# A change to a kernel

A Trainium2 kernel in Tile. Each change is traced through the code before it is run; then its result is given, and at the end why.

## The inputs

From the reference program:

~~~python
D_MODEL = 1024
BATCH = 1
SEQ = 1024
DEPTH = 2
GRID_W = 64
CTX_LEN = 256
CHUNK = 128
A_HEADS = 4
A_HEAD_DIM = 128
A_W = A_HEADS * A_HEAD_DIM
B_GROUPS = 4
B_GROUP_DIM = 128
B_W = B_GROUPS * B_GROUP_DIM
AB_IN = 3 * A_W + 2 * B_W
AB_OUT = A_W + B_W
C_HEADS = 16
C_KV_HEADS = 4
C_GROUP = C_HEADS // C_KV_HEADS
C_HEAD_DIM = 64
C_Q_W = C_HEADS * C_HEAD_DIM
C_KV_W = C_KV_HEADS * C_HEAD_DIM
C_IN = 2 * C_Q_W + 2 * C_KV_W
WINDOW = 128
Q_BLOCK = 128
ROPE_BASE = 10000.0
NORM_EPS = 1e-6
NEG_INF = -1e30
N_EVEN = (DEPTH + 1) // 2
N_ODD = DEPTH // 2
kernel_name = 'hybrid_gmlp_fnet_swa_prefix_trunk'
_drawn_inputs = setup_inputs
def setup_inputs(seed: int = 0) -> dict:
    key = jax.random.key(seed)
    ks = jax.random.split(key, 16)
    def nrm(k, shape, s):
        return jax.random.normal(k, shape, jnp.float32) * s
    return {
        'x': nrm(ks[0], (BATCH, SEQ, D_MODEL), 1.0),
        'c': nrm(ks[1], (BATCH, D_MODEL), 1.0),
        'ctx': nrm(ks[2], (BATCH, CTX_LEN, D_MODEL), 1.0),
        'c_ctx': nrm(ks[3], (D_MODEL,), 1.0),
        'norm_g': 1.0 + nrm(ks[4], (DEPTH, D_MODEL), 0.02),
        'ada_w': nrm(ks[5], (DEPTH, D_MODEL, 3 * D_MODEL), 0.5 * D_MODEL ** -0.5),
        'ada_b': nrm(ks[6], (DEPTH, 3 * D_MODEL), 0.02),
        'w_in_ab': nrm(ks[7], (N_EVEN, D_MODEL, AB_IN), D_MODEL ** -0.5),
        'v_norm_g': 1.0 + nrm(ks[8], (N_EVEN, A_W), 0.02),
        'spatial_w': nrm(ks[9], (N_EVEN, A_HEADS, CHUNK, CHUNK), CHUNK ** -0.5),
        'spatial_b': 1.0 + nrm(ks[10], (N_EVEN, A_HEADS, CHUNK), 0.02),
        'w_out_ab': nrm(ks[11], (N_EVEN, AB_OUT, D_MODEL), AB_OUT ** -0.5),
        'w_in_c': nrm(ks[12], (N_ODD, D_MODEL, C_IN), D_MODEL ** -0.5),
        'sink_logit': nrm(ks[13], (N_ODD, C_HEADS), 0.5),
        'w_out_c': nrm(ks[14], (N_ODD, C_Q_W, D_MODEL), C_Q_W ** -0.5),
        'final_g': 1.0 + nrm(ks[15], (D_MODEL,), 0.02),
    }
def setup_inputs(seed=0):
    import zlib
    import numpy as np
    out = dict(_drawn_inputs(seed))
    spreads = {}
    factors = {'ctx': 4.216,
     'norm_g': 8.0,
     'ada_b': 3.01,
     'v_norm_g': 8.0,
     'spatial_b': 8.0,
     'sink_logit': 8.0,
     'final_g': 2.865}
    for name, (base, spread) in spreads.items():
        noise = np.random.default_rng([zlib.crc32(name.encode()), seed]).standard_normal(out[name].shape)
        drawn = base * np.exp(spread * noise) if base else spread * noise
        out[name] = __import__('jax').numpy.asarray(drawn.astype(out[name].dtype))
    for name, factor in factors.items():
        out[name] = (out[name] * factor).astype(out[name].dtype)
    return out
~~~

## The kernel

This version passes the check below. Parts that the changes do not touch are left out, as marked.

~~~python
import heapq
from contextlib import ExitStack
import numpy as np
import concourse.bass as bass
import concourse.bass_isa as bass_isa
import concourse.tile as tile
from concourse import mybir
from concourse.masks import make_identity
F32 = mybir.dt.float32
BF16 = mybir.dt.bfloat16
F32R = mybir.dt.float32r
AF = mybir.ActivationFunctionType
# ... lines 13 to 20 left out
class Em:
# ... lines 22 to 30 left out
    def job(self, gen, t=None):
        def step():
            t = next(gen, None)
            if t is not None:
                self.at(t, step)
        self.at(self.now if t is None else t, step)
    def pop(self):
        t, _, fn = heapq.heappop(self.q)
        self.now = t
        self.T = max(self.T, t)
        fn()
    def wait(self, t):
        while self.q and self.q[0][0] <= max(t, self.T):
# ... lines 44 to 48 left out
    def until(self, cond):
        while not cond():
            self.pop()
        self.now = self.T
    def op(self, e, n, after=0.0):
# ... lines 54 to 59 left out
class K:
    def __init__(self, tc, es, A, out):
        self.tc, self.nc, self.es, self.A, self.out = tc, tc.nc, es, A, out
        self.uid = 0
        self.bl, self.rbs = {}, {}
    def pool(self, name, es=None, **kw):
        return (es or self.es).enter_context(self.tc.tile_pool(name=name, bufs=1, **kw))
    def t(self, pool, shape, dt, tag, bufs=1):
        self.uid += 1
        return pool.tile(list(shape), dt, name=f"{tag}_{self.uid}", tag=tag, bufs=bufs)
    def split(self, src, hi, lo, hi_eng="act", lo_eng="dve"):
        nc = self.nc
        if hi_eng == "act":
            nc.scalar.copy(out=hi, in_=src)
        elif hi_eng == "dve":
            nc.vector.tensor_copy(out=hi, in_=src)
        else:
            nc.gpsimd.tensor_copy(out=hi, in_=src)
        (nc.vector if lo_eng == "dve" else nc.gpsimd).tensor_tensor(
            out=lo, in0=src, in1=f32(hi), op=ALU.subtract)
    def mm3(self, ps, lhi, llo, rhi, rlo, first, last):
        mm = self.nc.tensor.matmul
        mm(ps, lhsT=lhi, rhs=rhi, start=first, stop=False)
        mm(ps, lhsT=lhi, rhs=rlo, start=False, stop=False)
        mm(ps, lhsT=llo, rhs=rhi, start=False, stop=last)
    def setup(self):
        nc, A = self.nc, self.A
        E = mybir.EngineType
        self.e = Em()
        self.rdy = {}
        self.banks = {"mm": 4, "aux": 4}
        self.rawfree, self.yfree, self.rfree, self.wuse = [2, 1, 0], 8, 5, 0
        self.lsrc, self.lraws, self.lsp = [], [], []
        self.es.enter_context(self.tc.manual_schedule(engines={E.PE, E.DVE, E.Activation, E.Pool}))
        self.const = self.pool("const")
        self.esH = [ExitStack() for _ in range(3)]
        self.Hp = [None] * 3
        for c in (1, 0, 2):
            self.Hp[c] = self.pool(f"H{c}", self.esH[c], side=RIGHT, reuse_waits="tile")
# ... lines 99 to 104 stand in the diff
        self.esA = ExitStack()
        self.AD = self.pool("AD", self.esA)
        self.RB = 5
        self.WB = 2
        self.TB = 4
        self.dram = self.pool("dram", space=DRAM)
        self.esP = ExitStack()
        self.ps = self.pool("ps", self.esP, space=PSUM)
        c = self.const
        cst = self.t(c, [128, 80], F32, "cst")
        self.dma(cst, A["cst"], ("cst",))
        self.adab = cst[:, 16:64].rearrange("p (l j) -> p l j", l=2)
        self.ng = cst[:, 64:80].rearrange("p (l j) -> p l j", l=2)
        self.ones = self.t(c, [128, 128], F32, "ones")
        nc.vector.memset(self.ones, 1.0)
        self.crow, self.crowi = zip(*[self.raw_get() for _ in range(2)])
        for i in range(2):
            nc.vector.memset(self.crow[i], 0.0)
        self.ident = self.t(c, [128, 128], F32, "ident")
        make_identity(nc, self.ident)
        self.eps = self.t(c, [128, 1], F32, "eps")
        nc.vector.memset(self.eps, EPS)
        self.ca = self.t(c, [128, 8, 2], F32, "ca")
        nc.scalar.activation(out=self.ca, in_=cst[:, 0:16].rearrange("p (k i) -> p k i", i=2), func=AF.Silu)
# ... lines 129 to 139 left out
        while e.T < 6.9:
# ... lines 141 to 144 left out
    def cond_rows(self):
# ... lines 146 to 161 left out
        self.rawfree += self.crowi
    def dma(self, out, in_, key=None, **kw):
# ... lines 164 to 168 left out
        if key:
            self.rdy[key] = t
        return t
    def have(self, *keys):
        for k in keys:
            while k not in self.rdy:
# ... lines 175 to 183 left out
        if self.banks[tag] == 0:
            self.e.until(lambda: self.banks[tag] > 0)
        self.banks[tag] -= 1
        return self.t(self.ps, [128, 512], F32, tag, 4)
    def unbank(self, tag):
        self.banks[tag] += 1
    def jbank(self, tag):
        while self.banks[tag] == 0:
            yield self.e.now + 0.3
        self.banks[tag] -= 1
        return self.t(self.ps, [128, 512], F32, tag, 4)
    def tt(self):
        return self.t(self.tmp, [128, 512], F32, "t", self.TB)
    def mm3e(self, ps, lhi, llo, rhi, rlo, first, last, n):
        self.mm3(ps, lhi, llo, rhi, rlo, first, last)
        return 3 * max(n / 2400, 0.1)
    def ytile(self, shape=(128, 1280)):
        self.yfree -= 1
        assert self.yfree >= 0
        return self.t(self.Y, shape, F32, "y", 8)
# ... lines 204 to 210 stand in the diff
            src, kind = self.lsrc.pop(0)
            raw, i = self.raw_get()
            t = self.dma(raw, src)
            self.lraws.append((raw, kind, t, i))
            e.at(t, self.wpump)
        while self.lraws:
            raw, kind, t, i = self.lraws[0]
            if t > e.now or (kind == "WS" and self.wuse == 2) or (kind == "R" and self.rfree == 0):
                break
            self.lraws.pop(0)
            if kind == "WS":
                self.wuse += 1
                hi = self.t(self.WS, [128, 1024], F32R, "wh", self.WB)
                lo = self.t(self.WS, [128, 1024], F32R, "wl", self.WB)
            else:
                hi, lo = self.rpair()
            parts = ((0, 512), (512, 1024)) if e.now < 18 else ((0, 1024),)
            for a, b in parts:
                self.split(raw[:, a:b], hi[:, a:b], lo[:, a:b], lo_eng="pool")
                x = e.op("P", b - a, e.op("A", b - a, e.now))
                t = x if a == 0 else t
            self.raw_free(i, e.free["P"] + 0.1)
            self.lsp.append((hi, lo, t))
    def raw_get(self):
        i = self.rawfree.pop()
        return self.t(self.wraw, [128, 1024], F32, f"raw{i}"), i
    def raw_free(self, i, t):
        def f():
            self.rawfree.append(i)
            self.wpump()
        self.e.at(t, f)
    def w_get(self):
        self.e.until(lambda: self.lsp)
        hi, lo, t = self.lsp.pop(0)
        self.e.wait(t)
        return hi, lo
    def w_rel(self):
        self.wuse -= 1
# ... lines 249 to 261 left out
    def ada_pe(self, raw, k, slot):
# ... lines 263 to 269 left out
        self.slots.append(slot)
# ... lines 271 to 279 left out
    def ttrs(self, raw, l, sec, j, pace=0.0):
# ... lines 281 to 285 left out
        for i in range(ncond):
            while pace and e.free["V"] > e.now + 0.2:
# ... lines 288 to 296 left out
    def h_first(self):
        nc, e = self.nc, self.e
        cols, junk = {}, None
        def ttr(k, i):
# ... lines 301 to 307 left out
            if i == 1:
                self.ada_cols(0, 0, cols[k], k, 1)
                self.rdy["sh", k] = e.op("V", 2)
                self.slots.append(self.araw[k][1])
# ... lines 312 to 315 left out
        pr = self.pr[0]
        for k in range(8):
            x = self.xt[0, k]
            b = self.sh[0][:, k, 0:1]
            hi, lo = self.hhi[0][:, k, :], self.hlo[0][:, k, :]
            yield from self.have(("sc", k))
            nc.vector.scalar_tensor_tensor(out=x, in0=x, scalar=self.sc[0][:, k, 0:1], in1=pr, op0=ALU.mult, op1=ALU.mult)
# ... lines 323 to 326 left out
            nc.scalar.activation(out=hi, in_=x, func=AF.Identity, bias=b, scale=1.0)
# ... lines 328 to 332 left out
            nc.vector.scalar_tensor_tensor(out=lo, in0=x, scalar=b, in1=f32(hi), op0=ALU.add, op1=ALU.subtract)
# ... lines 334 to 336 left out
        self.yfree += 4
# ... lines 338 to 341 left out
    def ada_rest(self):
# ... lines 343 to 345 left out
        def fetch():
            if todo and self.rawfree and len(raws) < 1:
                raw, i = self.raw_get()
                l, s, j = todo.pop(0)
                raws.append((raw, i, l, s, j, self.dma(raw, self.A["ada_wT"][l, s * 8 + j])))
        while todo or raws:
# ... lines 352 to 363 left out
    def rcast(self, acc, sq, n, t, tacc, mg=1.0):
# ... lines 365 to 392 left out
        pr = yield from self.jbank("aux")
        for b in range(nb):
            bs = slice(b * 128, b * 128 + 128)
            nc.tensor.matmul(pr[:, bs], lhsT=self.ones, rhs=dg[:, bs], start=True, stop=True)
        e.T += nb * 0.215
        return pr, e.T + 0.1
# ... lines 399 to 402 left out
    def norm0(self, c):
# ... lines 404 to 419 left out
        pr, t = yield from self.rcast(acc, sq, n, t, tp, 0.0 if c == 0 else 1.5)
        self.pr[c] = pr
        self.rdy["r", c] = t
    def h0(self, c):
# ... lines 424 to 430 left out
        pr = self.pr[c][:, :n]
        left = [8]
        def rest(k, stt, t):
            x = self.xt[c, k]
            b, s = (a[0][:, k, i:i + 1] for a in (self.sh, self.sc))
            hi, lo = self.hhi[c][:, k, :], self.hlo[c][:, k, :]
            yield from self.have(("sc", k), ("sh", k))
            yield max(t, e.now)
            if stt:
                nc.scalar.activation(out=hi, in_=x, func=AF.Identity, bias=b, scale=1.0)
                t = e.op("A", n, e.now)
                yield t
                nc.vector.scalar_tensor_tensor(out=lo, in0=x, scalar=b, in1=f32(hi), op0=ALU.add, op1=ALU.subtract)
                self.rdy["h", 0, c, k] = e.op("V", n, t)
            else:
                nc.scalar.activation(out=x, in_=x, func=AF.Identity, bias=b, scale=s)
                nc.scalar.copy(out=hi, in_=x)
                t = e.op("A", 2 * n, e.now)
                nc.gpsimd.tensor_tensor(out=lo, in0=x, in1=f32(hi), op=ALU.subtract)
                self.rdy["h", 0, c, k] = e.op("P", n, t)
            left[0] -= 1
            if left[0] == 0 and c == 2:
                self.yfree += 2
        for k in range(8):
# ... lines 455 to 457 left out
            if stt:
                nc.vector.scalar_tensor_tensor(out=x, in0=x, scalar=self.sc[0][:, k, i:i + 1], in1=pr, op0=ALU.mult, op1=ALU.mult)
            else:
                nc.vector.tensor_tensor(out=x, in0=x, in1=pr, op=ALU.mult)
# ... lines 462 to 464 left out
            e.job(rest(k, stt, t))
            yield t - 0.1
    STT = (None, (0, 2, 4, 6), ())
    def start(self):
        nc, A, e = self.nc, self.A, self.e
# ... lines 470 to 481 left out
        self.slots = list(range(8))
# ... lines 483 to 486 left out
        def a_dma(sec, k):
# ... lines 488 to 490 left out
            if sec:
                e.job(self.ada_pe(raw, k, i))
            else:
                self.araw[k] = raw, i
        def w_dma(src, kind):
            self.lsrc.append((src, kind))
# ... lines 497 to 499 left out
        wx = [(A["w1ii"][1, :, 2 * i:2 * i + 2, :].rearrange("p a n -> p (a n)"), "R") for i in range(4)]
        rawf = lambda: self.rawfree and len(self.lraws) < 2
# ... lines 502 to 507 left out
        wi = [(A["w1i"][j], "WS") for j in range(12)]
        dl += [(rawf, w_dma, wi[j]) for j in range(2)]
        dl += [(yes, x_dma, (1, k)) for k in range(8)]
        dl += [(lambda: "xc" in self.rdy, x_dma, (2, k)) for k in range(8)]
        def pump():
            while dl and dl[0][0]():
# ... lines 514 to 520 left out
        self.pr = {}
        e.job(self.cond_rows())
        for c in range(3):
            e.job(self.norm0(c))
            e.job(self.h0(c) if c else self.h_first())
        while ("h", 0, 0, 0) not in self.rdy or e.T < self.rdy["h", 0, 0, 0]:
# ... lines 527 to 531 left out
        for k in range(8):
            if k % 2 == 0:
                wx.append(self.w_get())
# ... lines 535 to 542 left out
        for j in range(2):
            self.ya.append(self.ytile())
            self.gemm_i(self.w01[j], 0, 0, self.put_u(j))
        for b in range(4, 8):
            p = self.bank("mm")
            for k in range(8):
                self.need(("h", 0, 1, k))
                self.xmm(p, b, k, wx)
            self.put_x(b, p)
        pss = [self.bank("mm") for _ in range(2)]
        for k in range(8):
            self.need(("h", 0, 2, k))
            for b in range(2):
                self.xmm(pss[b], 8 + b, k, wx)
                if k == 7:
                    self.put_x(8 + b, pss[b])
            if k % 2:
                self.rfree += 1
                self.tables()
        self.es0.close()
        self.rdy["xb"] = max(e.free["A"], e.free["V"]) + 0.1
        self.lsrc += wi[2:8] + [(A["w1ii"][0, :, 2 * i:2 * i + 2, :].rearrange("p a n -> p (a n)"), "R") for i in range(4)]
        self.lsrc += wi[8:12] + [(A["w1o"][j % 8], "WS") for j in range(16)] + [(A["w2i"][2 + i], "WS") for i in range(6)]
    def xmm(self, p, b, k, w):
        c = b // 4
        bs = slice((b % 4) * 128, (b % 4) * 128 + 128)
        hi, lo = w[k // 2]
        ws = slice((k % 2) * 512, (k % 2) * 512 + 512)
        self.e.pe(self.mm3e(p, self.hhi[c][:, k, bs], self.hlo[c][:, k, bs], hi[:, ws], lo[:, ws], k == 0, k == 7, 512))
    def put_x(self, b, p):
        nc, e = self.nc, self.e
        for g in range(4):
            (nc.scalar.copy if g % 2 == 0 else nc.vector.tensor_copy)(out=self.xb[g][:, b, :], in_=p[:, g * 128:(g + 1) * 128])
            e.op("AV"[g % 2], 128, e.T + 0.1)
        self.unbank("mm")
    def put_u(self, j):
        def f(p, c):
            o, n = CH[c]
            self.nc.scalar.copy(out=self.ya[j][:, o:o + n], in_=p[:, :n])
            self.e.op("A", n, self.e.T + 0.1)
            self.unbank("mm")
        return f
    def gemm_i(self, w, l, c, evac):
        n = CH[c][1]
        ps = self.bank("mm")
        for k in range(8):
            self.need(("h", l, c, k))
            ks = slice(k * 128, k * 128 + 128)
            self.e.pe(self.mm3e(ps[:, :n], w[0][:, ks], w[1][:, ks], self.hhi[c][:, k, :], self.hlo[c][:, k, :],
                                k == 0, k == 7, n))
        evac(ps, c)
    def tables(self):
        if not hasattr(self, "tabs"):
            self.tabs = []
            self.tsrc = [("tO0", 1024), ("tE", 1028), ("tO1", 1024), ("t2", 256)]
        while self.tsrc and self.rfree > 0:
            key, n = self.tsrc.pop(0)
            pr = self.rpair()
            for i in range(2):
                self.nc.gpsimd.dma_start(out=pr[i][:, :n], in_=self.A[key][i])
            self.tabs.append(pr)
            t = self.e.op("P", 500, self.e.now)
            self.rdy["tab", key] = t + 3.5
    def fft(self, g):
        nc, e = self.nc, self.e
        LF = self.LF
        tO0, tE, tO1, t2 = self.tabs
        tO = (tO0, tO1)
        x = self.xb[g]
        ADD, SUB = ALU.add, ALU.subtract
        def vtt(out, a, b, op, n, after=0.0):
            nc.vector.tensor_tensor(out=out, in0=a, in1=b, op=op)
            return e.op("V", n, after)
        te = self.tt().rearrange("p (a n) -> p a n", a=4)
        vtt(te, x[:, 0:4, :], x[:, 4:8, :], ADD, 512, e.now)
        t = vtt(x[:, 4:8, :], x[:, 0:4, :], x[:, 4:8, :], SUB, 512)
        yield e.now + 0.6
        vtt(x[:, 0:2, :], te[:, 0:2, :], te[:, 2:4, :], ADD, 256)
# ... lines 621 to 635 left out
        self.yfree += 1
        fg = self.ytile()
        self.f.append(fg)
        ab = self.rpair()
        abv = [a[:, 0:1028].rearrange("p (a n) -> p a n", a=2) for a in ab]
        for a in abv:
            nc.vector.memset(f32(a[:, :, 513:514]), 0.0)
        def ev(*parts):
            for src, o, n in parts:
                nc.scalar.copy(out=abv[0][:, :, o:o + n], in_=src)
                t = e.op("A", 2 * n, e.T + 0.1)
            yield t
            for src, o, n in parts:
                nc.vector.tensor_tensor(out=abv[1][:, :, o:o + n], in0=src, in1=f32(abv[0][:, :, o:o + n]), op=SUB)
                self.unbank("aux")
                t = e.op("V", 2 * n, t)
            return t
        v2 = lambda p, n: p[:, 0:2 * n].rearrange("p (a n) -> p a n", a=2)
        for k in ("tO0", "tO1"):
            yield from self.have(("tab", k))
        yield tl[4]
        pO = yield from self.jbank("aux")
        for s in range(4):
            hi, lo = tO[s // 2]
            cs = slice((s % 2) * 512, (s % 2) * 512 + 512)
            e.T += self.mm3e(pO, xh[:, 4 + s, :], xl[:, 4 + s, :], hi[:, cs], lo[:, cs], s == 0, s == 3, 512)
        if g == 3:
            self.rfree += 2
            e.at(e.T, self.wpump)
        tO_ = yield from ev((v2(pO, 256), 0, 256))
        yield from self.have(("tab", "tE"))
        yield tl[0]
        pE = yield from self.jbank("aux")
        for s in range(2):
            cs = slice(s * 258, s * 258 + 258)
            e.T += self.mm3e(pE[:, 0:258], xh[:, s, :], xl[:, s, :], tE[0][:, cs], tE[1][:, cs], s == 0, s == 1, 258)
        pF = yield from self.jbank("aux")
        for s in range(2):
            cs = slice(516 + s * 256, 516 + s * 256 + 256)
            e.T += self.mm3e(pF[:, 0:256], xh[:, 2 + s, :], xl[:, 2 + s, :], tE[0][:, cs], tE[1][:, cs], s == 0, s == 1, 256)
        tE_ = yield from ev((v2(pE, 129), 256, 129), (v2(pF, 128), 385, 128))
        yield tl[8]
        pC = yield from self.jbank("aux")
        for s in range(2):
            cs = slice(s * 258, s * 258 + 258)
            e.T += self.mm3e(pC[:, 0:258], xh[:, 8 + s, :], xl[:, 8 + s, :], tE[0][:, cs], tE[1][:, cs], s == 0, s == 1, 258)
        if g == 3:
            self.rfree += 1
            e.at(e.T, self.wpump)
# ... lines 685 to 714 left out
        self.rfree += 1
        yield tC
        yield from stage2(abc, 0, 130, [(0, 129, fg[:, 1024:1153], SUB), (1, 127, fg[:, 1279:1152:-1], ADD)])
        if g == 3:
            self.rfree += 1
# ... lines 720 to 768 left out
    def put_g(self, y, key):
        nc, e = self.nc, self.e
        def f(p, c):
# ... lines 772 to 776 left out
            def mul():
                ys = y[:, o:o + n]
                nc.vector.tensor_tensor(out=ys, in0=ys, in1=s[:, :n], op=ALU.mult)
                self.rdy["g", key, c] = e.op("V", n, t)
            e.at(t, mul)
        return f
    def ysplit(self, c, deps=True):
        nc, e = self.nc, self.e
        o, n = CH[c]
        for i in range(4):
            if c == 0:
                while self.rfree == 0:
                    yield e.now + 0.5
                pr = self.rpair()
            for j in range(2):
# ... lines 792 to 795 left out
                if c == 0:
                    hi, lo = (a[:, j * 512:j * 512 + n] for a in pr)
                else:
                    hi, lo = self.hhi[c][:, k, :], self.hlo[c][:, k, :]
                while e.free["V"] > e.now + 0.5:
                    yield e.free["V"] - 0.2
                y = self.ys[k][:, o:o + n]
                self.split(y, hi, lo, lo_eng="dve")
                self.yhl[c, k] = hi, lo
# ... lines 805 to 807 left out
    def layer0(self):
        nc, A, e = self.nc, self.A, self.e
        es1 = ExitStack()
        self.LF = self.pool("LF", es1, reuse_waits="tile")
        e.job(self.ffts(), self.rdy["xb"])
        e.job(self.ada_rest())
        for j in range(4):
            if j < 2:
                w = self.w01[j]
            else:
                w = self.w_get()
                e.until(lambda: self.yfree > 0)
                self.ya.append(self.ytile())
# ... lines 821 to 826 left out
                self.gemm_i(w, 0, c, self.put_g(self.ya[j], j))
            self.w_rel()
        self.need("fft")
        es1.close()
        self.ys = self.ya + self.f
        es1 = ExitStack()
        self.L0 = self.pool("L0", es1, reuse_waits="tile")
        self.sbb = self.t(self.L0, [128, 512], F32, "sbb")
        self.dma(self.sbb, A["s_b"].broadcast_to([128, 512]))
        self.vg = self.t(self.L0, [128, 4], F32, "vg")
        self.dma(self.vg, A["v_g"])
        self.sw = self.t(self.L0, [128, 512], F32, "sw")
        self.dma(self.sw, A["s_wT"], "sw")
        wv = [self.w_get()]
        for b in range(10):
            p = self.bank("mm")
            for k in range(8):
                if k // 2 == len(wv):
                    wv.append(self.w_get())
                self.xmm(p, b, k, wv)
            e.job(self.ln(b, p))
        self.rfree += 4
        self.yhl = {}
        e.job(self.ysplit(0))
        for j in range(4):
            w = self.w_get()
            for c in range(3):
                self.gemm_i(w, 0, c, self.put_g(self.f[j], 4 + j))
            self.w_rel()
        e.until(lambda: ("ln", 9) in self.rdy)
        es1.close()
        dum = self.t(self.const, [128, 1], F32, "dum2")
        nc.scalar.activation(out=dum, in_=self.eps, func=AF.Sqrt)
        e.op("A", 1500)
# ... lines 861 to 870 stand in the diff
            e.job(self.ysplit(c), e.T + 3.0)
        self.xrs = {}
        self.xq = [(0, j) for j in range(8)] + [(1, j) for j in range(8)]
        self.xr_free = 2
        self.xr_pump()
        for g in (0, 1):
            for j in range(8):
                w = self.w_get()
                for c in ((0,), (1, 2))[g]:
                    n = CH[c][1]
                    p = self.bank("mm")
                    for k in range(8):
                        self.need(("y", c, k))
                        ks = slice(k * 128, k * 128 + 128)
# ... lines 885 to 890 stand in the diff
        while self.xq and self.xr_free > 0:
            self.xr_free -= 1
            g, j = self.xq.pop(0)
            xr = self.t(self.OP, [128, 768], F32, "xr", 2)
            o, n = ((0, 512), (512, 768))[g]
            self.dma(xr[:, :n], self.A["xT"][:, j, o:o + n])
            self.xrs[g, j] = xr
    def out_evac(self, g, c, j, p):
        nc, e = self.nc, self.e
        o, n = CH[c]
        ci = 1 if c == 2 else 0
        xr = self.xrs[g, j][:, (0, 0, 512)[c]:(0, 0, 512)[c] + n]
        x1 = self.ys[j][:, o:o + n]
        nc.vector.scalar_tensor_tensor(out=x1, in0=p[:, :n], scalar=self.gt[0][:, j, ci:ci + 1], in1=xr,
                                       op0=ALU.mult, op1=ALU.add)
        t = e.op("V", n, e.T + 0.1)
        self.unbank("mm")
        if c != 1:
# ... lines 909 to 913 left out
        acc = self.oacc[c]
        if j == 0:
            nc.scalar.activation(out=acc, in_=x1, func=AF.Square)
            e.op("A", n, t)
            return
        def square():
            sq = self.tt()[:, :n]
            nc.scalar.activation(out=sq, in_=x1, func=AF.Square)
            t1 = e.op("A", n, t)
            if j < 7:
                nc.gpsimd.tensor_tensor(out=acc, in0=acc, in1=sq, op=ALU.add)
                e.op("P", n, t1)
            else:
                e.job(self.fin(c, acc, sq, t1, e.free["P"] + 0.1))
        e.at(t, square)
    def fin(self, c, acc, sq, t, tacc):
        nc, e = self.nc, self.e
        o, n = CH[c]
# ... lines 932 to 937 stand in the diff
            xn = self.tt()[:, :n]
            b = self.sh[1][:, k, i:i + 1]
            nc.vector.scalar_tensor_tensor(out=xn, in0=self.ys[k][:, o:o + n], scalar=self.sc[1][:, k, i:i + 1],
                                           in1=pr[:, :n], op0=ALU.mult, op1=ALU.mult)
            t = e.op("V", n, t)
            yield t
            hi = self.hhi[c][:, k, :]
            nc.scalar.activation(out=hi, in_=xn, func=AF.Identity, bias=b, scale=1.0)
            t = e.op("A", n, t)
            yield t
            nc.vector.scalar_tensor_tensor(out=self.hlo[c][:, k, :], in0=xn, scalar=b, in1=f32(hi),
                                           op0=ALU.add, op1=ALU.subtract)
            self.rdy["h", 1, c, k] = t = e.op("V", n, t)
            if c > 0:
                yield t + self.FP
        self.unbank("aux")
        self.rdy["fin", c] = e.now
    FP = 1.5
    def rope(self, p, rt, scale, then, pool):
        nc, e = self.nc, self.e
        x = self.t(pool, [128, 512], F32, "rx", 2)
        nc.scalar.mul(out=x, in_=p, mul=scale)
        self.unbank("mm")
        t = e.op("A", 512, e.T + 0.1)
        yield t
        sw = self.tt()
        nc.vector.stream_shuffle(out=sw, in_=x, mask=[i ^ 16 for i in range(32)])
        e.op("V", 512, t)
        yield from self.have(("rt", id(rt)))
        t = e.now
        nc.gpsimd.tensor_tensor(out=x, in0=x, in1=rt[:, 0, :], op=ALU.mult)
        tp = e.op("P", 650, t)
        nc.vector.tensor_tensor(out=sw, in0=sw, in1=rt[:, 1, :], op=ALU.mult)
        t = e.op("V", 512, t)
        yield max(t, tp)
        nc.vector.tensor_tensor(out=x, in0=x, in1=sw, op=ALU.add)
        yield from then(x, e.op("V", 512, e.now), sw)
# ... lines 975 to 977 left out
    def layer1(self):
        nc, A, e = self.nc, self.A, self.e
# ... lines 980 to 989 left out
        self.rd = [self.t(self.dram, [16, 128], F32, f"rd{n}") for n in range(8)]
        self.lsrc += [(A["w2i"][t], "WS") for t in (0, 8, 1, 9)]
        self.lsrc += [(A["w2v"][:, 4 * i:4 * i + 4, :].rearrange("p a n -> p (a n)"), "WS") for i in range(2)]
        self.lsrc += [(A["w2i"][10 + i], "WS") for i in range(8)] + [(A["w2i"][2], "WS")]
        def put_q(i):
            def put(x, t, sw):
                yield t
                self.split(x, sw.bitcast(F32R), x.bitcast(F32R), lo_eng="pool")
                t = e.op("P", 512, e.op("A", 512, t))
                yield t
                self.q_store(i, 0, sw, x)
                self.rdy["q", i] = t
                e.dma(512 * 512)
                e.dma(512 * 512)
            return put
        def gemm_q(i, evac):
            w = self.w_get()
# ... lines 1007 to 1013 stand in the diff
        self.esO.close()
        self.esA.close()
        self.esY.close()
        G1 = self.pool("L1", reuse_waits="tile")
        self.G = self.t(G1, [128, 8, 1024], F32, "G")
# ... lines 1019 to 1032 stand in the diff
                for ee in range(2):
                    a, b = slice(64 * ee, 64 * ee + 64), slice(64 - 64 * ee, 128 - 64 * ee)
                    kj = self.kk[2 * t + ee]
                    nc.scalar.copy(out=kj[a, o:o + n], in_=x[a, :n])
                    nc.vector.tensor_tensor(out=kj[b, o:o + n], in0=x[a, :n], in1=f32(kj[a, o:o + n]), op=ALU.subtract)
                    tx = e.op("V", n, e.op("A", n, tx))
                yield tx
            return f
        def ctx_k(t, p):
            x = self.tt()
            nc.scalar.copy(out=x[:, :256], in_=p[:, :256])
            self.unbank("mm")
            yield from put_k(t, 2)(x, e.op("A", 256, e.T + 0.1))
        for t in range(2):
            w = self.w_get()
# ... lines 1048 to 1054 stand in the diff
            for h in range(2):
                if len(wv) == h:
                    wv.append(self.w_get())
                hi, lo = wv[h]
                for p, b in zip(pss, bl):
                    c = b // 4
                    bs = slice((b % 4) * 128, (b % 4) * 128 + 128)
                    for k in range(4 * h, 4 * h + 4):
                        ws = slice((k % 4) * 256, (k % 4) * 256 + 256)
                        e.pe(self.mm3e(p[:, :256], self.hhi[c][:, k, bs], self.hlo[c][:, k, bs], hi[:, ws], lo[:, ws], k == 0, k == 7, 256))
                    if h == 0:
                        continue
                    src = p[:, 0:256].rearrange("p (j d) -> p j d", j=4)
                    vh = self.V[:, b, :, 0:64]
                    nc.scalar.copy(out=vh, in_=src)
                    nc.vector.tensor_tensor(out=self.V[:, b, :, 64:128], in0=src, in1=f32(vh), op=ALU.subtract)
                    e.op("V", 256, e.op("A", 256, e.T + 0.1))
                    self.unbank("mm")
# ... lines 1073 to 1088 left out
        while e.q:
# ... lines 1090 to 1093 left out
        self.esP.close()
        self.attention()
    def mm_steps(self, ps, n, w, rhs):
        for k in range(8):
            ks = slice(k * 128, k * 128 + 128)
            for i, (a, b) in enumerate(((0, 0), (0, 1), (1, 0))):
                self.nc.tensor.matmul(ps[:, :n], lhsT=w[a][:, ks], rhs=rhs[k][b], start=k == 0 and i == 0, stop=k == 7 and i == 2)
                self.du = 0.231 * n / 512
                yield
    def attention(self):
        nc, A = self.nc, self.A
        E = mybir.EngineType
        esT = ExitStack()
        self.AT = self.pool("AT", esT, reuse_waits="tile")
        self.ps = self.pool("ps2", space=PSUM, reuse_waits="tile")
        self.MMB = 2
        for tag, b in (("pt", 2), ("O", 1)):
            for _ in range(b):
# ... lines 1112 to 1118 stand in the diff
        CH[:] = [(0, 512), (512, 512)]
        U = self.U
        self.fill, self.dq, self.dq2, self.sq, self.sq2, self.credit = [], [], [], [], [], 0.0
        self.wsrc = [A["w2i"][2 + i] for i in range(1, 16)] + [A["w2o"][j % 8] for j in range(22)]
        self.WT, self.wn = None, 0
        self.gth = self.t(self.const, [128, 8], F32, "gth")
        nc.vector.tensor_scalar(out=self.gth, in0=self.gt[1][:, :, 0], scalar1=0.5, scalar2=None, op0=ALU.mult)
        self.raws, self.rawi, self.done7 = [], 0, set()
        self.w_dma()
        self.fill += [self.gen_q(), self.gen_g()]
        self.F(1.0)
        self.F(self.PRO[0])
        for pr in range(2):
            U[0].S(pr)
            for e in range(2):
                U[0].ttr(pr, e)
            self.F(self.PRO[1 + pr])
            for e in range(2):
                U[0].exp(pr, e)
            if pr == 0:
# ... lines 1139 to 1143 left out
        for i, u in enumerate(U):
            if i == self.SPLIT:
                self.drain()
                self.esH[1].close()
                self.OP = self.pool("YS", side=RIGHT, reuse_waits="tile")
                self.acc = [self.t(self.OP, [128, n], F32, f"oacc{c}") for c, (_, n) in enumerate(CH)]
                self.rhs = {}
                self.y_split(0)
                self.fill.append(self.gen_out())
# ... lines 1153 to 1155 left out
            for _, _, fn in sorted(self.period(U, i, nf), key=lambda x: x[:2]):
                fn()
        while self.fill:
            self.F(1.0)
        while self.dq:
            self.pop(self.dq)
        while self.dq2:
# ... lines 1163 to 1168 left out
    def tail(self):
# ... lines 1170 to 1172 left out
        while self.sq2:
# ... lines 1174 to 1182 left out
        for j in (6, 7, 0, 1, 2, 3, 4, 5):
            xr = self.xr.pop(0)
            self.xr_next()
            T.append((j, xr, self.t(self.ps, [128, 512], F32, "mm", self.MMB)))
# ... lines 1187 to 1193 left out
            for n, ((i, xr, p), k) in enumerate(steps):
# ... lines 1195 to 1198 left out
                if k == 7 and i < 5:
                    self.dq.append(lambda i=i, p=p, xr=xr: self.t_evac(i, p, xr, acc, i == 6))
# ... lines 1201 to 1207 left out
                if k == 7 and i > 5:
                    self.dq.append(lambda i=i, p=p, xr=xr: self.t_evac(i, p, xr, acc, i == 6))
        while fin:
            if next(fin[0], 0) == 0:
                fin.pop(0)
        while self.dq:
# ... lines 1214 to 1229 left out
    def final(self, o, n, acc, ro, last=None):
# ... lines 1231 to 1252 left out
        r = self.t(self.const, [128, 4], F32, f"rl{o}")
# ... lines 1254 to 1267 left out
        pr = self.R3[:, ro:ro + n]
        for b in range(nb):
            bs = slice(b * 128, b * 128 + 128)
            nc.tensor.matmul(pr[:, bs], lhsT=self.ones, rhs=dg[:, bs], start=True, stop=True)
        if last:
            rb = self.t(self.WT, [128, 256], F32, "rlast")
            nc.scalar.copy(out=rb, in_=pr)
        yield 1
        if o == 0:
            for k in range(8):
                ot = self.t(self.WT, [128, 512], F32, "ot", 8)
                nc.vector.scalar_tensor_tensor(out=ot, in0=self.G[:, k, o:o + n], scalar=self.fg[:, k:k + 1], in1=pr,
# ... lines 1280 to 1284 left out
        for k in range(8):
            if last and k in (1, 4):
                nc.gpsimd.tensor_tensor(out=ot[:, k, :], in0=self.G[:, k, o:o + n], in1=rb, op=ALU.mult)
            else:
                nc.vector.tensor_tensor(out=ot[:, k, :], in0=self.G[:, k, o:o + n], in1=pr, op=ALU.mult)
# ... lines 1290 to 1293 left out
    def F(self, x):
        self.credit += x
        while self.fill and self.credit > 0:
# ... lines 1297 to 1304 left out
    def drain(self):
        while self.fill:
# ... lines 1307 to 1309 left out
        while self.dq:
            self.pop(self.dq)
        while self.dq2:
            self.pop(self.dq2)
        self.credit = 0.0
    def w_dma(self):
        while len(self.raws) < 2 and self.wsrc:
# ... lines 1317 to 1319 left out
            self.raws.append(raw)
    def w_split(self):
        if self.raws and len(self.wready) < 2 and (self.WT or self.wn < 31):
            raw = self.raws.pop(0)
            pool, tg, nb = (self.WT, "x", 2) if self.wn >= 31 else (self.AT, "3", 1) if self.wn % 3 == 1 else (self.WS, "", 2)
            self.wn += 1
            hi, lo = (self.t(pool, [128, 1024], F32R, x + tg, nb) for x in ("wh", "wl"))
            self.split(raw, hi, lo, lo_eng="pool")
            self.wready.append((hi, lo))
            self.w_dma()
    def w_next(self):
        while len(self.dq) > 1:
# ... lines 1332 to 1336 left out
    def gen_q(self):
        h1 = [(self.hhi[1][:, k, :], self.hlo[1][:, k, :]) for k in range(8)]
        for i in range(8):
# ... lines 1340 to 1342 left out
            self.dq.append(lambda p=p, i=i: self.q_evac(p, i))
    def q_evac(self, p, i):
# ... lines 1345 to 1347 left out
        def shuffle():
            nc.vector.stream_shuffle(out=sw, in_=x, mask=[i ^ 16 for i in range(32)])
            nc.gpsimd.tensor_tensor(out=x, in0=x, in1=self.rt[1][:, 0, :], op=ALU.mult)
        def add():
            nc.vector.tensor_tensor(out=sw, in0=sw, in1=self.rt[1][:, 1, :], op=ALU.mult)
# ... lines 1353 to 1355 left out
    def gen_g(self):
        h1 = [(self.hhi[1][:, k, :], self.hlo[1][:, k, :]) for k in range(8)]
        for i in range(8):
# ... lines 1359 to 1361 left out
            self.dq.append(lambda p=p, i=i: self.g_evac(p, i))
    def g_evac(self, p, i):
        t = self.t(self.tmp, [128, 512], F32, "t", self.TB)
        self.nc.scalar.activation(out=t, in_=p, func=AF.Tanh, scale=0.5)
        self.dq2.append(lambda: self.nc.vector.scalar_tensor_tensor(
            out=self.G[:, i, 512:1024], in0=t, scalar=1.0, in1=p, op0=ALU.add, op1=ALU.mult))
    def y_split(self, c, ks=range(8)):
        o, n = CH[c]
        for k in ks:
            self.rhs[c, k] = hl = tuple(self.t(self.OP, [128, 512], F32R, f"y{x}{k}") for x in "hl")
            for q, hs in ((self.sq, slice(0, 256 if c else 512)), (self.sq2, slice(256, 512)))[:1 + c]:
                q.append((c, k, hs, lambda k=k, hs=hs, hl=hl: self.split(
# ... lines 1374 to 1380 left out
    def need_y(self, c, hs, k):
        while any(x[:2] == (c, k) and x[2].start == hs.start for x in self.sq + self.sq2):
            self.pop_y()
    def xr_next(self):
        if self.xrl:
            j, o, hs = self.xrl.pop(0)
            xr = self.t(self.OP, [128, 512], F32, "xr", 2)
            self.nc.sync.dma_start(out=xr[:, hs], in_=self.x1d[:, j, o + hs.start:o + hs.stop])
            self.xr.append(xr)
    def gen_out(self):
# ... lines 1391 to 1395 left out
        for c in range(2):
            hs = slice(0, 256 if c else 512)
            o, n = CH[c][0], hs.stop
            for j in range(8):
# ... lines 1400 to 1415 left out
                self.dq.append(lambda a=(c, j, p, xr, hs): self.o_evac(*a))
    def o_evac(self, c, j, p, xr, hs):
# ... lines 1418 to 1432 left out
        self.dq2.append(square)
    def period(self, U, i, nf):
# ... lines 1435 to 1439 left out
        def at(t, fn, *args):
            ev.append((t, len(ev), lambda: fn(*args)))
# ... lines 1442 to 1495 left out
    def block_a(self, n):
# ... lines 1497 to 1499 left out
        rt = self.t(self.AT, [16, 128], F32, "rt", 1)
        nc.scalar.copy(out=rt, in_=p[0:16, 0:128])
        nc.sync.dma_start(out=self.rd[n], in_=rt)
    def block_r(self, n):
        rb = self.rbs[n] = self.t(self.AT, [128, 8, 128], F32, "rb", 1)
# ... lines 1505 to 1526 left out
class Unit:
# ... lines 1528 to 1543 left out
    def S(self, pr):
# ... lines 1545 to 1547 left out
        for e, o_, t0, nn in ((0, 512 - W, self.b0 * 128, W), (1, 1024, self.b0 * 128, W), (0, 512, 1024, 256), (1, 768, 1024, 256)):
            hs = slice((2 * pr + e) * 128, (2 * pr + e) * 128 + 128)
            nc.tensor.matmul(S[:, o_:o_ + nn], lhsT=self.qh[:, hs], rhs=kk[:, t0:t0 + nn], start=True, stop=False)
            nc.tensor.matmul(S[:, o_:o_ + nn], lhsT=self.ql[:, hs], rhs=kk[:, t0:t0 + nn], start=False, stop=True)
    def ttr(self, pr, e):
# ... lines 1553 to 1556 left out
        if pr == 0 and e == 0:
            self.P = {}
            if j == 0:
                k.bl[n] = [k.t(k.AT, [128, w], F32, tg, 2) for tg, w in (("rinv", 16), ("osum", 1024), ("m", 32))]
                k.bl[n][1] = k.bl[n][1].rearrange("p (a q) -> p a q", a=8)
            self.rinv, self.osum, self.m = k.bl[n]
        if e == 0:
            self.P[pr] = k.t(k.AT, [128, 2, 640], F32, "P", 4)
        h = 4 * j + 2 * pr + e
        so = (512 - W, 768)[e]
        nc.vector.tensor_tensor_reduce(out=self.P[pr][:, e, :T], in0=k.S[:, so:so + T], in1=k.mask[:, m],
                                       scale=-1.0, scalar=k.nsink[:, h:h + 1], op0=ALU.add, op1=ALU.min,
                                       accum_out=self.m[:, h:h + 1])
    def exp(self, pr, e):
        T = self.W + 256
        h = 4 * self.j + 2 * pr + e
        P = self.P[pr][:, e, :T]
        self.K.nc.scalar.activation(out=P, in_=P, func=AF.Exp, bias=self.m[:, h:h + 1], scale=-1.0,
                                    accum_out=self.m[:, 16 + h:17 + h])
    def denom(self, part):
        k, nc = self.K, self.K.nc
        a, b = (4 * self.j, 4 * self.j + 4) if self.n == 7 else (0, 16)
        if part == 0:
            self.es = k.t(k.AT, [128, 16], F32, "es", 3)
# ... lines 1581 to 1594 left out
    def ph(self, ci):
        k = self.K
        self.hl[ci] = (k.t(k.AT, [128, 512], F32R, "ph", 3), k.t(k.AT, [128, 512], F32R, "pl", 3))
        k.nc.scalar.copy(out=self.hl[ci][0], in_=self.pt[ci])
    def pl(self, ci):
        hi, lo = self.hl[ci]
        self.K.nc.vector.tensor_tensor(out=lo, in0=self.pt.pop(ci), in1=f32(hi), op=ALU.subtract)
# ... lines 1602 to 1622 left out
def _hl(a):
# ... lines 1624 to 1626 left out
    hi = r.astype(np.uint32).view(np.float32)
    return np.stack([hi, a - hi])
def consts():
    C = {}
# ... lines 1631 to 1653 left out
    C["rope"] = np.stack([np.tile(np.concatenate(t, 0), (2, 1)) for t in (cs, sn)]).astype(np.float32)
    q, kk = np.arange(128)[:, None], np.arange(128)[None, :]
    L = np.where(kk >= q, 0.0, -1e30)
    R = np.where(kk <= q, 0.0, -1e30)
    Z = np.zeros((128, 128))
    C["mask"] = np.concatenate([Z, Z, L, Z, R, Z, Z, L, Z, Z, Z, R], 1).astype(np.float32)
    C["t2"] = _hl(np.concatenate([np.cos(a), np.sin(a)], 1) / np.sqrt(1024 * 128))
    return C
def host(inp):
# ... lines 1663 to 1677 left out
    wi = np.concatenate([w[:, 0:512], w[:, 1024:1536], w[:, 2048:2560]], 1)
    H["w1i"] = ac(wi.reshape(8, 128, 12, 128).transpose(2, 1, 0, 3).reshape(12, 128, 1024))
    wii = np.stack([w[:, 512:1024], w[:, 1536:2048]])
    H["w1ii"] = ac(wii.reshape(2, 8, 128, 512).transpose(0, 2, 1, 3))
# ... lines 1682 to 1686 left out
    wi = np.concatenate([w[:, 1024:1280], w[:, 0:1024], w[:, 1536:2560]], 1)
    H["w2i"] = ac(wi.reshape(8, 128, 18, 128).transpose(2, 1, 0, 3).reshape(18, 128, 1024))
# ... lines 1689 to 1693 left out
def kernel(**inputs):
# ... lines 1695 to 1701 left out
    for name, a in arrays.items():
        aps[name] = nc.dram_tensor(f"in_{name}_dram", a.shape, _mybir.dt.from_np(a.dtype), kind="ExternalInput").ap()
    out = nc.dram_tensor("out_0_dram", (128, 8, 1024), _mybir.dt.float32, kind="ExternalOutput").ap()
# ... lines 1705 to 1714 left out
~~~

## The check

Each version is built for the chip and then run in the instruction-level simulator with its race detector on. The run must end, and the outputs must be finite and agree with the reference within bounds. A version can fail by a data race, a semaphore race, a deadlock, NaN or inf, wrong values, a read of memory that it has not written, or a refusal by the build. The simulator fills memory that was never written with NaN and refuses most reads of bytes that still belong to an earlier tile. Tile gives a tile its slot at its first write; tiles of one tag take their slots in the order in which the code first writes them, while other ready work may be reordered; a deadlock over slots is found when the kernel is built.

## Change 1, to the kernel above

~~~diff
--- before.py
+++ after.py
@@ -99,6 +99,8 @@
         self.wraw = self.pool("wrawp")
         self.tmp = self.pool("tmp")
         self.WS = self.pool("WS")
+        self.RT = self.pool("RT")
+        self.rn = {"rh": 0, "rl": 0}
         self.esY = ExitStack()
         self.Y = self.pool("Y", self.esY)
         self.R = self.pool("R", self.esY)
@@ -204,7 +206,14 @@
     def rpair(self):
         self.rfree -= 1
         assert self.rfree >= 0
-        return [self.t(self.R, [128, 1032], F32R, tg, self.RB) for tg in ("rh", "rl")]
+        return [self.rtile(tg, F32R) for tg in ("rh", "rl")]
+    def rtile(self, tg, dt):
+        n = self.rn[tg]
+        self.rn[tg] += 1
+        if n % self.RB == self.RX:
+            return self.t(self.RT, [128, 1032], dt, tg)
+        return self.t(self.R, [128, 1032], dt, tg, self.RB - 1)
+    RX = 0
     def wpump(self):
         e = self.e
         while self.lsrc and self.rawfree and len(self.lraws) < 2:
@@ -861,10 +870,11 @@
         self.x1d = self.t(self.dram, [128, 8, 1280], F32, "x1d")
         self.esO = ExitStack()
         self.OP = self.pool("OP", self.esO, reuse_waits="tile")
-        oa = self.t(self.R, [128, 1032], F32, "rl", self.RB)
+        assert self.rn["rh"] % self.RB == self.RX
+        oa = self.rtile("rl", F32)
         self.oacc = [oa[:, 0:512], oa[:, 512:1024], self.t(self.OP, [128, 256], F32, "oacc2")]
-        self.rt0 = self.t(self.R, [128, 1032], F32, "rh", self.RB)[:, :1024].rearrange("p (a t) -> p a t", a=2)
-        self.rope_dma(self.rt0, 0)
+        self.rt = [self.rope_tile("rh")]
+        self.rope_dma(self.rt[0], 0)
         for c in range(3):
             self.new_h(c)
         for c in (1, 2):
@@ -885,6 +895,8 @@
                         e.pe(self.mm3e(p[:, :n], w[0][:, ks], w[1][:, ks], *self.yhl[c, k], k == 0, k == 7, n))
                     self.out_evac(g, c, j, p)
                 self.w_rel()
+    def rope_tile(self, tg):
+        return self.t(self.RT, [128, 1032], F32, tg)[:, :1024].rearrange("p (a t) -> p a t", a=2)
     def rope_dma(self, rt, c):
         self.dma(rt, self.A["rope"][:, :, c * 512:(c + 1) * 512].rearrange("a p t -> p a t"), ("rt", id(rt)))
     def xr_pump(self):
@@ -932,6 +944,9 @@
         i = 1 if c == 2 else 0
         pr, t = yield from self.rcast(acc, sq, n, t, tacc)
         yield t
+        if c == 1:
+            self.rt.append(self.rope_tile("rl"))
+            self.rope_dma(self.rt[1], 1)
         if c > 0:
             self.new_h(c)
         for k in range(8):
@@ -1007,7 +1022,7 @@
             self.gemm_i(w, 1, 0, lambda p, c: evac(p))
             self.w_rel()
         for i in range(5):
-            gemm_q(i, lambda p: e.job(self.rope(p, self.rt0, 0.125, put_q(i), self.OP)))
+            gemm_q(i, lambda p: e.job(self.rope(p, self.rt[0], 0.125, put_q(i), self.OP)))
         q5 = []
         gemm_q(5, q5.append)
         e.until(lambda: all(k in self.rdy for k in (("fin", 0), ("fin", 1), ("fin", 2), ("q", 4), "ada")))
@@ -1019,14 +1034,9 @@
         self.V = self.t(G1, [128, 10, 4, 128], F32R, "V")
         self.kk = [self.t(G1, [128, 1280], F32R, f"kk{j}") for j in range(4)]
         es = ExitStack()
-        rt1 = self.t(G1, [128, 2, 512], F32, "rope1")
         self.QL = G1
         R1 = self.pool("R1", es, reuse_waits="tile")
-        rt0 = self.t(R1, [128, 2, 512], F32, "rope0b")
-        self.rt = [rt0, rt1]
-        for c in range(2):
-            self.rope_dma(self.rt[c], c)
-        e.job(self.rope(q5[0], rt0, 0.125, put_q(5), R1))
+        e.job(self.rope(q5[0], self.rt[0], 0.125, put_q(5), R1))
         def put_k(t, c):
             o, n = CH[c]
             def f(x, tx, sw=None):
@@ -1048,7 +1058,7 @@
             for c in range(3):
                 self.gemm_i(w, 1, c, lambda p, c: e.job(self.rope(p, self.rt[c], 1.0, put_k(t, c), R1) if c < 2 else ctx_k(t, p)))
             self.w_rel()
-            gemm_q(6 + t, lambda p: e.job(self.rope(p, rt0, 0.125, put_q(6 + t), R1)))
+            gemm_q(6 + t, lambda p: e.job(self.rope(p, self.rt[0], 0.125, put_q(6 + t), R1)))
         wv = [self.w_get()]
         for bl in (range(4), range(4, 6), range(6, 10)):
             pss = [self.bank("mm") for _ in bl]
@@ -1112,7 +1122,7 @@
                 self.t(self.ps, [128, 512], F32, tag, b)
         self.S = self.t(self.ps, [128, 1536], F32, "S")
         self.AUX = ("mm", 2)
-        self.mask = self.t(self.AT, [128, 1536], BF16, "mask")
+        self.mask = self.t(self.RT, [128, 2064], BF16, "rh")[:, :1536]
         nc.gpsimd.dma_start(out=self.mask, in_=A["mask"])
         self.nsink = self.t(self.AT, [128, 16], F32, "nsink")
         nc.vector.tensor_scalar(out=self.nsink, in0=self.sink, scalar1=-1.0, scalar2=None, op0=ALU.mult)
~~~

### Trace

1. Hunks in order.
 - Setup adds pool `RT` (outside `esY`) and counters `rn`.
 - `rpair` goes through `rtile`: tile n of tags `rh` and `rl` goes to the one `RT` slot when `n % 5 == 0`, else to `R`, now 4 slots per tag.
 - Layer 0's end gains an assert; `oa` comes from `rtile("rl")` and rope half 0 from `RT` tag `rh`.
 - `rope_tile` is new. `fin(1)` writes rope half 1 into `RT` tag `rl`.
 - The query ropes read `self.rt[0]`; `rope1` and `rope0b` go away with their DMAs.
 - The mask becomes a bf16 `[128, 2064]` tile on `RT` tag `rh`, sliced to 1536.

2. Space. Before, `R` held 5 slots of 1032*4 = 4128 bytes for each of two tags. After, `R` holds 4 and `RT` 1, so the sum is unchanged in the early phase. Later, `RT` stays after `esY.close()`: two slots, 8256 bytes. Against that, `rope1` (4096 bytes) and `rope0b` (4096) vanish from `L1` and `R1`, and the mask (3072) vanishes from `AT`. Growth is nearly nil and a full total cannot be formed.

3. Does the end-of-layer assert hold? Printed `rpair` calls:
 - 4 for `wx`, through `wpump` kind "R": n = 0..3.
 - 4 in `tables()`.
 - One `ab = self.rpair()` in each of four `fft(g)` runs.
 - 4 for `w1ii[0]`.
 - 4 in `ysplit(0)`.
 The sum is 20, and 20 % 5 = 0 = `RX`. The assert passes on the printed lines, and `oa` is n = 20 in `RT`. The `ysplit(0)` pairs 16..19 all sit in `R`, so the four live y pairs fill exactly its four slots.

4. First trips of the slot split. n = 0 (`wx[0]`) takes `RT`; n = 1, 2, 3 take three `R` slots; `rfree` goes 5 to 1. By k = 1 of the context chunk, `tO0` is n = 4, in `R`'s fourth slot, and `tE` is n = 5, in `RT`. Its slot belonged to `wx[0]`, whose last matmul is k = 1 of block 9, already emitted. So that DMA waits on an earlier PE instruction only, and it can proceed.

5. The next trips. k = 3 gives `tO1`, n = 6, in the slot left by `wx[1]`. k = 5 gives `t2`, n = 7, in the slot of `wx[2]`. k = 7 raises `rfree` to 1 with `tsrc` empty. State: `R` holds 4, 6, 7 with one slot free; `RT` holds 5, which is `tE`.

6. Which tiles follow? `fft(0)` takes `ab` as n = 8, in `R`'s last free slot, so `rfree` is 0. It is returned by the `self.rfree += 1` printed before the context `stage2`. `fft(1)` takes n = 9, which reuses that slot. Could an "R" weight from `wpump` slip in first? The "R" entries sit behind six "WS" entries, `wi[2:8]`, and are taken only with `rfree > 0`. The calls that free room for them are the `g == 3` lines `self.rfree += 2` and `e.at(e.T, self.wpump)`. An earlier intrusion would take the single pair the transform needs, and `rpair` asserts on that. The order 8, 9, 10, 11 for the four `ab` pairs is what the printed lines give.

7. The middle trip, `fft(2)`: `ab` is n = 10, and 10 % 5 = 0, so both of its tiles are asked of `RT`. Is the `RT` slot free? It holds n = 5, `tE`. The count `rfree` is 1 at this point because n = 9 came back, but the free slot is in `R`, not in `RT`. The counter no longer describes the slot that is asked for.

8. How long does `tE` live? Every run unpacks `tO0, tE, tO1, t2 = self.tabs` and reads `tE[0][:, cs]` and `tE[1][:, cs]` in the `pE`, `pF` and `pC` loops. Its return is the `if g == 3: self.rfree += 1` after the `pC` loop. So matmuls of g = 2 and g = 3 still read n = 5, and they are emitted after the first write of n = 10.

9. That first write is `nc.vector.memset(f32(a[:, :, 513:514]), 0.0)` over `ab`. It needs the release of `tE`, which depends on all accessors of `tE`, the g = 3 matmuls among them. Those matmuls need `xh` and `xl` of g = 3, derived through `vtt` work such as `vtt(te, x[:, 0:4, :], ...)` on the Vector queue. The schedule is manual for PE, DVE, Activation and Pool, so later Vector work stands behind the memset. Even inside g = 2, the results of the `pE` and `pF` matmuls are evacuated into `abv[0]` and `abv[1]`, the tile that has no slot. The chain closes on itself: memset waits for tE's release, which waits for g = 3 PE reads, which wait for Vector work behind the memset.

10. Was this present before? With one pool of five slots, n = 10 needed any free slot, and the one n = 9 gave back served. The split removes that freedom; it is a new cycle.

11. Could unseen lines shift the residues? Lines 470 to 507 and 685 to 714 are left out and could hold more `rpair` calls. The four tables and the four `ab` pairs are consecutive, and all tables live into g = 3. Only a residue that sends no `ab` pair to a slot that a table holds keeps the tables clear, and that would need extra pairs before the tables. The printed `rfree` returns show no such pairs, and the count 20 agrees with the assert.

12. Remaining places.
 - `rope_tile("rl")` in `fin(1)` follows the `rcast` that takes acc of chunk 1, and `oacc[0]` is finished by the earlier chunk 0 job; the Tile release orders its DMA.
 - The mask takes `rh` after `rt[0]`'s last rope reads in layer 1, before `attention()`. It is a gpsimd DMA, and the Trainium skill's DMA page allows a cast only there. 1536 of 2064 elements are written and used.
 - `self.rt[1]` is appended in `fin(1)`, and the `until` on `("fin", 1)` precedes its first use in layer 1; key `("rt", id(rt))` is set by the same `rope_dma`.
 None of these adds a fault.

13. Weighing. The late changes look sound. The slot split should fail much earlier, in the third transform: tile 10 is bound to the single `RT` slot while `tE` holds it until the fourth. It does not depend on timing once the order is as printed. The forecast is a cyclic wait over slots, found at build; the doubt lies in left-out `rpair` calls.

Verdict before the run: it deadlocks (chance of passing: 14 in 100).

### Result

The version deadlocked.

~~~text
DeadlockException: Deadlock detected!
Tile raw2_260_1576 (needed by I-1577, InstDMACopy from kernel.py::166) is waiting for a slot of tag 'raw2' of pool 'wrawp' (bufs=1); all of that tag's slots are held by raw2_182_1161.
Tile raw1_291_1756 (needed by I-1757, InstDMACopy from kernel.py::166) is waiting for a slot of tag 'raw1' of pool 'wrawp' (bufs=1); all of that tag's slots are held by raw1_215_1328.
Tile rh_221_1361 (needed by I-1363, InstMemset from kernel.py::651) is waiting for a slot of tag 'rh' of pool 'RT' (bufs=1); all of that tag's slots are held by rh_139_905.
Tile raw0_234_1441 (needed by I-1442, InstDMACopy from kernel.py::166) is waiting for a slot of tag 'raw0' of pool 'wrawp' (bufs=1); all of that tag's slots are held by raw0_224_1373.
If the tiles on a line above must be live at the same time, raise bufs= for their tag or give some of them another tag.
  line 1715, in kernel: with _tile.TileContext(nc) as tc:
~~~

## Trying a fix

Steps 7 to 9 found it: I-1363, the `memset` at 651, needs rh_221_1361, tile 10, on `RT`, held by rh_139_905, tile 5, `tE`. The three raw lines follow. `RT` must take only pairs whose predecessor there is finished: 0, 5, 14, 20.

~~~diff
--- before.py
+++ after.py
@@ -211,8 +211,8 @@
         n = self.rn[tg]
         self.rn[tg] += 1
-        if n % self.RB == self.RX:
+        if n in self.RX:
             return self.t(self.RT, [128, 1032], dt, tg)
         return self.t(self.R, [128, 1032], dt, tg, self.RB - 1)
-    RX = 0
+    RX = (0, 5, 14, 20)
     def wpump(self):
         e = self.e
@@ -871,5 +871,5 @@
         self.esO = ExitStack()
         self.OP = self.pool("OP", self.esO, reuse_waits="tile")
-        assert self.rn["rh"] % self.RB == self.RX
+        assert self.rn["rh"] == self.RX[-1]
         oa = self.rtile("rl", F32)
         self.oacc = [oa[:, 0:512], oa[:, 512:1024], self.t(self.OP, [128, 256], F32, "oacc2")]
~~~

Tiles 8 to 11 now share the `R` slot left by tile 3. Tiles 12 and 13 follow tO0 and tO1, 14 follows `tE` on `RT`, 15 follows the last `ab` or `t2`, 16 to 19 fill `R`, and `oa` follows 14. The assert becomes exact, so a left-out pair would show. Remaining risks are that count and some 1088 more bytes beside `AT`; the order looks forced by `rfree`, so passing is likely. Chance of passing: 84 in 100.

The patched version passed the check.

The patch cures the fault for the check: `RT` no longer gets an `ab` pair while `tE` is read, so the cycle is gone. The patched version was not run on a chip. The passed assert bears out 20 pairs; the order rests partly on left-out lines. "`RT` must take only pairs" 0, 5, 14, 20 is too strict. A predecessor need not be finished, so long as its last use does not wait for the new tile. Given up is the even rotation, for a list that any pair added before the assert breaks.

## Why change 1 failed

The deciding rule comes from the message: a tile needs a free slot of its own tag and pool. A slot free in another pool does not serve, although `rfree` counts both alike. Before the change, one pool of five slots let an `ab` pair take the slot that the previous transform had returned. That the holder is `tE` follows from the count.

On a chip. The build stops while the instructions are being ordered, so no program exists and nothing reaches a chip.

The trace in hindsight. Steps 7 to 9 decided it by the right cause, and the message confirms the pool, tag and memset.

Step 6 is false in "The calls that free room for them are the `g == 3` lines": the unconditional `self.rfree += 1` in every transform also frees a pair.

Step 11 is false in part where it says that lines 470 to 507 are left out: some of them, such as the `wx` list, are printed.

Step 11 rested on left-out lines, and the message does not print the index. The patched version settles the count: its assert asks for exactly 20 pairs and passed, which is the printed sum, so no left-out call adds one before it. Step 9's Vector order across transforms stays a guess in part, since `ffts` is left out.

To carry over. When one tag's slots are split into two pools by a running index, list which live tile each index lands on, and compare the lifetimes on the single slot. A shared free counter no longer proves that the chosen slot is free.
